# A change to a kernel

A Trainium2 kernel in Tile. Each change is traced through the code before it is run; then its result is given, and at the end why.

## The inputs

From the reference program:

~~~python
D_MODEL = 1024
BATCH = 1
SEQ = 2048
DEPTH = 1
D_MIX = D_MODEL
A_HEAD_DIM = 64
A_HEADS = (D_MIX // 2) // A_HEAD_DIM
A_WIDTH = A_HEADS * A_HEAD_DIM
DILATED_PATTERNS = ((128, 1), (512, 4), (2048, 16))
BLOCK = 128
B_HEADS = 8
QK_NOPE_DIM = 64
QK_ROPE_DIM = 32
V_HEAD_DIM = (D_MIX - A_WIDTH) // B_HEADS
B_WIDTH = B_HEADS * V_HEAD_DIM
Q_LORA_RANK = 256
KV_LORA_RANK = 128
ROPE_THETA = 10000.0
REL_BUCKETS = 32
REL_MAX_DISTANCE = 2048
EPS = 1e-6
IN_SPLITS = (A_WIDTH, A_WIDTH, A_WIDTH, A_WIDTH,
             Q_LORA_RANK, KV_LORA_RANK, QK_ROPE_DIM, B_WIDTH)
IN_COLS = sum(IN_SPLITS)
kernel_name = "hybrid_dilated_swa_mla_gated"
_drawn_inputs = setup_inputs
def setup_inputs(seed: int = 0) -> dict:
    key = jax.random.key(seed)
    ks = jax.random.split(key, 18)
    f32 = jnp.float32
    def nrm(k, shape, scale):
        return jax.random.normal(k, shape, f32) * scale
    def gain(k, shape):
        return 1.0 + 0.05 * jax.random.normal(k, shape, f32)
    x = jax.random.normal(ks[0], (BATCH, SEQ, D_MODEL), f32)
    offsets = jax.random.randint(ks[1], (BATCH, 1), 0, 1024, dtype=jnp.int32)
    positions = (jnp.arange(SEQ, dtype=jnp.int32)[None, :] + offsets).astype(jnp.int32)
    return {
        "x": x,
        "positions": positions,
        "rel_bias": nrm(ks[2], (REL_BUCKETS, A_HEADS), 0.1),
        "norm_gain": gain(ks[3], (DEPTH, D_MODEL)),
        "w_in": nrm(ks[4], (DEPTH, D_MODEL, IN_COLS), D_MODEL ** -0.5),
        "a_q_gain": gain(ks[5], (DEPTH, A_HEAD_DIM)),
        "a_k_gain": gain(ks[6], (DEPTH, A_HEAD_DIM)),
        "q_c_gain": gain(ks[7], (DEPTH, Q_LORA_RANK)),
        "w_uq": nrm(ks[8], (DEPTH, Q_LORA_RANK, B_HEADS * (QK_NOPE_DIM + QK_ROPE_DIM)), Q_LORA_RANK ** -0.5),
        "kv_c_gain": gain(ks[9], (DEPTH, KV_LORA_RANK)),
        "w_ukv": nrm(ks[10], (DEPTH, KV_LORA_RANK, B_HEADS * (QK_NOPE_DIM + V_HEAD_DIM)), KV_LORA_RANK ** -0.5),
        "qn_gain": gain(ks[11], (DEPTH, QK_NOPE_DIM)),
        "qr_gain": gain(ks[12], (DEPTH, QK_ROPE_DIM)),
        "kn_gain": gain(ks[13], (DEPTH, QK_NOPE_DIM)),
        "kr_gain": gain(ks[14], (DEPTH, QK_ROPE_DIM)),
        "w_out": nrm(ks[15], (DEPTH, D_MIX, D_MODEL), D_MIX ** -0.5),
    }
def setup_inputs(seed=0):
    import zlib
    import numpy as np
    out = dict(_drawn_inputs(seed))
    spreads = {}
    factors = {'rel_bias': 8.0,
     'norm_gain': 8.0,
     'a_q_gain': 8.0,
     'a_k_gain': 8.0,
     'q_c_gain': 8.0,
     'kv_c_gain': 8.0,
     'qn_gain': 8.0,
     'qr_gain': 8.0,
     'kn_gain': 8.0,
     'kr_gain': 8.0}
    for name, (base, spread) in spreads.items():
        noise = np.random.default_rng([zlib.crc32(name.encode()), seed]).standard_normal(out[name].shape)
        drawn = base * np.exp(spread * noise) if base else spread * noise
        out[name] = __import__('jax').numpy.asarray(drawn.astype(out[name].dtype))
    for name, factor in factors.items():
        out[name] = (out[name] * factor).astype(out[name].dtype)
    return out
~~~

## The kernel

This version passes the check below. Parts that the changes do not touch are left out, as marked.

~~~python
from contextlib import ExitStack
import numpy as np
import concourse.bass as bass
import concourse.tile as tile
from concourse import mybir
from concourse._compat import with_exitstack
import concourse._compat as _compat
def _warn_once_fixed(msg, *args, **kwargs):
    kwargs.pop("level", None)
    pass
_compat.warn_once_per_call_stack = _warn_once_fixed
_compat.log.warn_once_per_call_stack = _warn_once_fixed
try:
    import concourse.bass as _b
    _b.log.warn_once_per_call_stack = _warn_once_fixed
except Exception:
    pass
F32 = mybir.dt.float32
F32R = mybir.dt.float32r
I32 = mybir.dt.int32
AF = mybir.ActivationFunctionType
OP = mybir.AluOpType
AX = mybir.AxisListType
S = 2048
D = 1024
NB = 16
EPS = 1e-6
NEG = -1e30
TWO_PI_PARTS = (6.28125, 0.00193023681640625, 5.066394805908203e-06, 3.958120942115784e-09,
                1.0231815394945443e-11)
NP = 15
LEAD = 4
EVD = 1
PVD = 2
LAG = 18
B3 = (1,)
# ... lines 37 to 47 stand in the diff
    def __init__(self):
        self.live = []
    def add(self, stages):
        self.live.append(list(stages))
    def tick(self):
        for u in self.live:
            u.pop(0)()
        self.live = [u for u in self.live if u]
    def drain(self):
        while self.live:
            self.tick()
def weave(a, b):
    n, m = len(a), len(b)
    i = j = 0
    while i < n or j < m:
        if j >= m or (i < n and i * m <= j * n):
            a[i]()
            i += 1
        else:
            b[j]()
            j += 1
def f32(ap):
    return ap.bitcast(F32)
@with_exitstack
def hybrid_kernel(ctx: ExitStack, tc: tile.TileContext, x, positions, rel_bias, norm_gain, w_in,
                  a_q_gain, a_k_gain, q_c_gain, w_uq, kv_c_gain, w_ukv, qn_gain, qr_gain,
                  kn_gain, kr_gain, w_out, cmat, ctri, conehot, cinv, out, dbg=None):
    nc = tc.nc
    pe, dve, act, pool, sp = nc.tensor, nc.vector, nc.scalar, nc.gpsimd, nc.sync
    PSUM = bass.MemoryType.PSUM
    DRAM = bass.MemoryType.DRAM
    xv = x[0].rearrange("(b p) d -> p b d", p=128)
    yv = out[0].rearrange("(b p) d -> p b d", p=128)
    w_in = w_in[0].rearrange("(t p) n -> p t n", p=128)
    w_uq = w_uq[0].rearrange("(t p) n -> p t n", p=128)
    w_ukv = w_ukv[0]
    w_out = w_out[0].rearrange("(t p) n -> p t n", p=128)
    cp = ctx.enter_context(tc.tile_pool(name="consts", bufs=1))
    dr = ctx.enter_context(tc.tile_pool(name="dram", bufs=1, space=DRAM))
    qT = dr.tile([2, 4, 128, S], F32, name="qT")
    kT = dr.tile([2, 4, 128, S], F32, name="kT")
# ... lines 89 to 95 stand in the diff
    biasD = dr.tile([8, 128, 640], F32, name="biasD")
    CM = cp.tile([128, 272], F32, name="CM")
    sp.dma_start(CM, cmat)
    ident = CM[:, 0:128]
    D8, R8 = CM[:, 128:136], CM[:, 136:152]
    D32, R32 = CM[:, 152:184], CM[:, 184:188]
    D8b, R8b = CM[:, 188:196], CM[:, 196:212]
    D32b, R32b = CM[:, 212:244], CM[:, 244:248]
    CNT = CM[:, 248:251]
    mhalf = CM[:, 252:272]
    def rstd_pow(dst, src, n):
        pool.tensor_tensor(dst, src, mhalf[:, 0:n], op=OP.pow)
    def bcast_rows(ap, n):
        return bass.AP(tensor=ap.tensor, offset=ap.offset, ap=[[0, 128], [1, n]])
    ST = {n: ExitStack() for n in ("p1", "pz", "ps1", "psz", "pp", "pas", "pa2", "pb0", "pb2", "po1", "po2", "pss", "pso", "psx")}
    def pool_of(n, side, space=None):
        kw = dict(space=space) if space else {}
        return ST[n].enter_context(tc.tile_pool(name=n, bufs=1, side=side, reuse_waits="tile", **kw))
    PZ = pool_of("pz", "right")
    psZ = pool_of("psz", "right", PSUM)
    P1 = pool_of("p1", "left")
    psA = pool_of("ps1", "left", PSUM)
    def xtile(shape, dt=F32):
        return P1.tile(shape, dt, name="xt", tag="xt", bufs=3)
    mm_n = [0]
    def mm_tile():
        mm_n[0] += 1
        if mm_n[0] % 3:
            return psZ.tile([128, 512], F32, name="mz", bufs=2)
        return psA.tile([128, 512], F32, name="mm", bufs=1)
    def tp_tile():
        return psA.tile([128, 4, 128], F32, name="tp", bufs=3)
    deferred = []
    ends = []
    def store(dst, src):
        deferred.append((clock[0] + 1, dst, src))
    def flush(always=False):
        while deferred and (always or deferred[0][0] <= clock[0]):
            _, dst, src = deferred.pop(0)
            act.dma_start(dst, src)
    clock = [0]
    ng = cp.tile([128, 8], F32, name="ng")
    hTh, hTl = {}, {}
    XT, RST = {}, {}
    def x_load(b):
        XT[b] = xtile([128, D])
        sp.dma_start(XT[b], xv[:, b, :])
    def junk_tile():
        return P1.tile([128, 512], mybir.dt.bfloat16, name="junk", bufs=1)
    def h0(b):
        st = P1.tile([128, 4], F32, name="hst", bufs=3)
        for u in range(2):
            act.activation(junk_tile(), XT[b][:, 512 * u:512 * u + 512], AF.Square, accum_out=st[:, 2 * u:2 * u + 1])
        dve.tensor_tensor(st[:, 1:2], st[:, 0:1], st[:, 2:3], op=OP.add)
        dve.tensor_scalar(st[:, 1:2], st[:, 1:2], 1.0 / D, EPS, op0=OP.mult, op1=OP.add)
        rstd_pow(st[:, 2:3], st[:, 1:2], 1)
        RST[b] = st
    def h1(b):
        dve.tensor_scalar(XT[b], XT[b], RST[b][:, 2:3], None, op0=OP.mult)
    def h2(b):
# ... lines 156 to 159 left out
        for u in range(2):
# ... lines 161 to 166 left out
            act.activation(dh, tp, AF.Copy)
# ... lines 168 to 182 left out
    def w_load(n):
# ... lines 184 to 189 left out
        sp.dma_start(r[:, :, :n0], w_in[:, s, c0:c0 + n0])
        if n1:
            sp.dma_start(r[:, :, n0:n0 + n1], w_in[:, s, c1:c1 + n1])
    def w_split(n):
# ... lines 194 to 201 left out
        r = WRAW.pop(n)
        for j in range(2):
            k = 2 * u + j
            wh = WH[key][:, k, :w]
            act.activation(wh, r[:, j, :w], AF.Copy, scale=ng[:, k:k + 1])
            dve.scalar_tensor_tensor(WL[key][:, k, :w], r[:, j, :w], ng[:, k:k + 1], f32(wh),
                                     op0=OP.mult, op1=OP.subtract)
        w_load(n + 2)
    sp.dma_start(ng, norm_gain.rearrange("o (k p) -> p (o k)", p=128))
# ... lines 211 to 215 left out
    pos_i = P1.tile([NB, 128], I32, name="pos_i")
    sp.dma_start(pos_i, positions.rearrange("o (b p) -> (o b) p", p=128))
    invf = P1.tile([128, 16], F32, name="invf")
    sp.dma_start(invf, bcast_rows(cinv, 16))
    gains = {}
    for nm, ap, n in (("qr", qr_gain, 32), ("kr", kr_gain, 32)):
        gains[nm] = P1.tile([128, n], F32, name="g_" + nm)
        sp.dma_start(gains[nm], bcast_rows(ap, n))
    ugain = P1.tile([128, 3], F32, name="ugain")
    sp.dma_start(ugain[:, 0:2], q_c_gain.rearrange("o (k p) -> p (o k)", p=128))
    sp.dma_start(ugain[:, 2:3], kv_c_gain.rearrange("o (k p) -> p (o k)", p=128))
    gcol = P1.tile([128, 6], F32, name="gcol")
    dve.memset(gcol, 1.0)
    for i, ap in enumerate((a_q_gain, a_k_gain, qn_gain, kn_gain)):
        src = bass.AP(tensor=ap.tensor, offset=ap.offset, ap=[[1, 64], [1, 1]])
        sp.dma_start(gcol[0:64, i:i + 1], src)
        if i < 2:
            sp.dma_start(gcol[64:128, i:i + 1], src)
# ... lines 234 to 237 left out
    dve.scalar_tensor_tensor(gcol[:, 4:5], gcol[:, 0:1], 0.125, gcol[:, 1:2], op0=OP.mult, op1=OP.mult)
# ... lines 239 to 242 left out
    def rope_tables():
        a = xtile([128, 4, NB, 16])
        ti = xtile([128, NB, 16], I32)
        pf = P1.tile([128, NB], F32, name="pf")
        pt = P1.tile([NB, 128], F32, name="pt")
        dve.tensor_copy(pt, pos_i)
        tp = tp_tile()[:, 0, :NB]
        pe.transpose(tp, pt, ident[0:NB, 0:NB])
        dve.tensor_copy(pf, tp)
        ang, t1, t2, t3 = (a[:, i] for i in range(4))
        dve.tensor_tensor(ang, pf[:, :, None].to_broadcast([128, NB, 16]),
                          invf[:, None, :].to_broadcast([128, NB, 16]), op=OP.mult)
        dve.tensor_scalar(ti, ang, 0.15915494309189535, None, op0=OP.mult)
        dve.tensor_copy(t1, ti)
        for part in TWO_PI_PARTS:
            dve.scalar_tensor_tensor(ang, t1, -part, ang, op0=OP.mult, op1=OP.add)
        for cmp_op, lim, add in ((OP.is_gt, 3.1415927410125732, -6.283185307179586),
                                 (OP.is_lt, -3.1415927410125732, 6.283185307179586)):
            dve.tensor_scalar(t1, ang, lim, add, op0=cmp_op, op1=OP.mult)
            dve.tensor_add(ang, ang, t1)
        dve.tensor_scalar(ang, ang, 3.1415925, -3.1415925, op0=OP.min, op1=OP.max)
        for nm in "cs":
            tabs[nm] = P1.tile([128, NB, 16], F32, name="tab_" + nm)
# ... lines 266 to 268 left out
        dve.tensor_scalar(tabs["c"], t3, -2.0, 1.0, op0=OP.mult, op1=OP.add)
    uqh = P1.tile([128, 2, 768], F32R, name="uqh")
    uql = P1.tile([128, 2, 768], F32R, name="uql")
    ukh = P1.tile([128, 1024], F32R, name="ukh")
    ukl = P1.tile([128, 1024], F32R, name="ukl")
    def up_weights(u):
# ... lines 275 to 279 left out
        sp.dma_start(r, src)
        g = ugain[:, u:u + 1]
        act.activation(hi, r, AF.Copy, scale=g)
        dve.scalar_tensor_tensor(lo, r, g, f32(hi), op0=OP.mult, op1=OP.subtract)
    relm = P1.tile([33, 8], F32, name="relm")
    def bias_setup():
        dve.memset(relm, NEG)
        sp.dma_start(relm[0:32, :], rel_bias)
    OH = {}
    def bias_oh(i):
        OH[i] = xtile([33, 512])
        sp.dma_start(OH[i], conehot[:, i * 512:(i + 1) * 512])
    def bias_mm(i):
        p = tp_tile().rearrange("p a b -> p (a b)")
        pe.matmul(p[0:8, :], relm, OH[i], start=True, stop=True)
        st = xtile([8, 512])
        act.activation(st, p[0:8, :], AF.Copy)
        store(BV[i], st)
    def bias_rows(i):
        n = 256 if i < 2 else 128
        bv, bd = BV[:], biasD[:]
        sp.dma_start(bass.AP(tensor=bd.tensor, offset=bd.offset + 256 * i, ap=[[81920, 8], [640, 128], [1, n]]),
                     bass.AP(tensor=bv.tensor, offset=bv.offset + 4096 * i + 127, ap=[[512, 8], [-1, 128], [1, n]]))
    cT = P1.tile([128, 8, 3, 128], F32, name="cT")
    krr = P1.tile([128, 8, 32], F32, name="krr")
# ... lines 305 to 313 left out
    def v_hi(nh, src):
        v = P1.tile([128, 5, 2, 64], F32R, name="vst", bufs=2)[:, :nh]
        src = src.rearrange("p (h d) -> p h d", d=64)
        act.activation(v[:, :, 0, :], src, AF.Copy)
        return v, src
    def v_lo(v, src, b, h0_):
        dve.tensor_sub(v[:, :, 1, :], src, f32(v[:, :, 0, :]))
        store(vA[h0_:h0_ + v.shape[1]].rearrange("h (b p) d -> p b h d", p=128)[:, b],
              f32(v.rearrange("p h u d -> p h (u d)")))
    def qraw_tile():
        return P1.tile([128, 256], F32, name="qraw", bufs=5)
    def unit_g0(key, b):
        st = {}
        def s1():
            ps = PS[key, b]
            m = st["m"] = P1.tile([128, 4], F32, name="cst", bufs=3)
            raw = st["raw"] = qraw_tile()
            act.activation(raw, ps[:, :256], AF.Copy)
            st["v"] = v_hi(1, ps[:, 256:320])
            act.activation(junk_tile()[:, :256], raw, AF.Square, accum_out=m[:, 0:1])
        def s2():
            m = st["m"]
            v_lo(*st["v"], b, 0)
            dve.tensor_scalar(m[:, 1:2], m[:, 0:1], 1.0 / 256, EPS, op0=OP.mult, op1=OP.add)
            rstd_pow(m[:, 2:3], m[:, 1:2], 1)
        def s3():
            dve.tensor_scalar(st["raw"], st["raw"], st["m"][:, 2:3], None, op0=OP.mult)
        def s4():
# ... lines 342 to 344 left out
            act.activation(cT[:, b % 8, 0:2, :], tp[:, 0:2, :], AF.Copy)
        return [lambda: mm_tok(key, 320, b), s1, s2, s3, s4]
    def unit_g1(key, b):
        st = {}
        def s1():
            ps = PS[key, b]
            m = st["m"] = P1.tile([128, 8], F32, name="cst1", bufs=3)
            raw = st["raw"] = qraw_tile()
            act.activation(raw[:, :160], ps[:, :160], AF.Copy)
# ... lines 354 to 356 left out
        def s2():
            m = st["m"]
            v_lo(*st["v"], b, 1)
            dve.tensor_tensor(m[:, 2:4], m[:, 0:2], CNT[:, 1:3], op=OP.mult)
            dve.tensor_scalar(m[:, 2:4], m[:, 2:4], EPS, None, op0=OP.add)
            rstd_pow(m[:, 4:6], m[:, 2:4], 2)
        def s3():
            raw, m = st["raw"], st["m"]
            dve.tensor_scalar(raw[:, :128], raw[:, :128], m[:, 4:5], None, op0=OP.mult)
            kr = raw[:, 128:160]
            dve.scalar_tensor_tensor(kr, kr, m[:, 5:6], gains["kr"], op0=OP.mult, op1=OP.mult)
            for i, nm in enumerate("cs"):
                pool.tensor_tensor(raw[:, 160 + 32 * i:192 + 32 * i].rearrange("p (u f) -> p u f", u=2),
                                   kr.rearrange("p (u f) -> p u f", u=2),
                                   tabs[nm][:, b, None, :].to_broadcast([128, 2, 16]), op=OP.mult)
            pool.tensor_tensor(krr[:, b % 8, 0:16], raw[:, 160:176], raw[:, 208:224], op=OP.subtract)
            pool.tensor_tensor(krr[:, b % 8, 16:32], raw[:, 192:208], raw[:, 176:192], op=OP.add)
        def s4():
            tp = tp_tile()
            pe.transpose(tp[:, 0, :], st["raw"][:, 0:128], ident)
            act.activation(cT[:, b % 8, 2, :], tp[:, 0, :], AF.Copy)
        return [lambda: mm_tok(key, 288, b), s1, s2, s3, s4]
    def unit_g2(key, b):
        st = {}
# ... lines 381 to 383 left out
    def unit_qk(key, b, p0, isq):
        st = {}
        def s1():
            raw = st["raw"] = qraw_tile().rearrange("p (h d) -> p h d", d=64)
            sq = st["sq"] = P1.tile([128, 4, 64], F32, name="sq", bufs=2)
            act.activation(raw, PS[key, b][:, :256].rearrange("p (h d) -> p h d", d=64), AF.Copy)
            act.activation(sq, raw, AF.Square)
        def s2():
            m = st["m"] = P1.tile([128, 12], F32, name="qst", bufs=3)
            dve.tensor_reduce(m[:, 0:4], st["sq"], axis=AX.X, op=OP.add)
            dve.tensor_scalar(m[:, 4:8], m[:, 0:4], 1.0 / 64, EPS, op0=OP.mult, op1=OP.add)
            rstd_pow(m[:, 8:12], m[:, 4:8], 4)
        def s3():
            dve.tensor_tensor(st["raw"], st["raw"], st["m"][:, 8:12, None].to_broadcast([128, 4, 64]), op=OP.mult)
        def s4():
            tp = st["tp"] = tp_tile()
# ... lines 400 to 403 left out
            t = P1.tile([128, 2, 2, 128], F32R, name="qst_", bufs=2)
            if isq:
                act.activation(t[:, :, 0, :], tp[:, 0:2, :], AF.Copy, scale=gAcol)
                ends.append(lambda: dve.scalar_tensor_tensor(
                    t[:, :, 1, :], tp[:, 0:2, :], gAcol, f32(t[:, :, 0, :]), op0=OP.mult, op1=OP.subtract))
                for u in range(2):
                    store(qT[u, p0:p0 + 2, :, cols].rearrange("e p c -> p e c"), f32(t[:, :, u, :]))
            else:
                act.activation(t[:, :, 0, :], tp[:, 0:2, :], AF.Copy)
                ends.append(lambda: dve.tensor_sub(t[:, :, 1, :], tp[:, 0:2, :], f32(t[:, :, 0, :])))
                for u in range(2):
                    store(kT[u, p0:p0 + 2].rearrange("e (t d) c -> d (e t) c", t=2)[:, :, cols],
                          f32(t[64 * u:64 * u + 64].rearrange("p e t c -> p (e t) c")))
        return [lambda: mm_tok(key, 256, b), s1, s2, s3, s4]
    def unit_z(key, j, c, row):
        st = {}
        def s0():
            ps = st["ps"] = mm_tile() if P1 is not None else psZ.tile([128, 512], F32, name="mz", bufs=2)
            for k in range(8):
                mm3(ps, WH[key][:, k, j * 128:(j + 1) * 128], WL[key][:, k, j * 128:(j + 1) * 128],
                    hTh[c][:, k, :], hTl[c][:, k, :], k == 0, k == 7)
        def s1():
            t = PZ.tile([128, 512], F32, name="zst", bufs=2)
            act.activation(t, st["ps"], AF.Tanh, scale=0.5)
            dve.scalar_tensor_tensor(t, t, 1.0, st["ps"], op0=OP.add, op1=OP.mult)
            store(GD[row][:, c * 512:(c + 1) * 512], t)
        return [s0, s1]
    def post(b, kind):
        st = {}
        c8 = b % 8
        isq = kind == "q"
        w = 96 if isq else 128
        dst = qB if isq else kB
        def split_c():
            ks = slice(0, 2) if isq else slice(2, 3)
            ch = st["ch"] = P1.tile([128, 2, 128], F32R, name="ch", bufs=1)[:, :ks.stop - ks.start]
            cl = st["cl"] = P1.tile([128, 2, 128], F32R, name="cl", bufs=1)[:, :ks.stop - ks.start]
            act.activation(ch, cT[:, c8, ks, :], AF.Copy)
            st["ks"] = ks
        def split_l():
            dve.tensor_sub(st["cl"], cT[:, c8, st["ks"], :], f32(st["ch"]))
        def up():
            p = st["p"] = [psA.tile([128, 512], F32, name="up", bufs=2) for _ in range(2)]
            for u in range(2):
                if isq:
                    for k in range(2):
                        mm3(p[u][:, :384], st["ch"][:, k, :], st["cl"][:, k, :],
                            uqh[:, k, u * 384:(u + 1) * 384], uql[:, k, u * 384:(u + 1) * 384],
                            k == 0, k == 1)
                else:
                    mm3(p[u], st["ch"][:, 0, :], st["cl"][:, 0, :],
                        ukh[:, u * 512:(u + 1) * 512], ukl[:, u * 512:(u + 1) * 512], True, True)
        def evac():
            st["r"] = P1.tile([128, 1024], F32, name="praw", bufs=3)
            r = st["r"] = st["r"][:, :8 * w].rearrange("p (h d) -> p h d", d=w)
            for u, p in enumerate(st["p"]):
                act.activation(r[:, 4 * u:4 * u + 4, :], p[:, :4 * w].rearrange("p (h d) -> p h d", d=w), AF.Copy)
        def norm():
            r = st["r"]
            sw = 96 if isq else 64
            sq = st["sq"] = P1.tile([128, 8, 96], F32, name="psq", bufs=1)
            act.activation(sq[:, :, :sw], r[:, :, :sw], AF.Square)
        def norm2():
            sq = st["sq"]
            m = st["m"] = P1.tile([128, 48], F32, name="pst", bufs=2)
            dve.tensor_reduce(m[:, 0:8], sq[:, :, 0:64], axis=AX.X, op=OP.add)
            dve.tensor_scalar(m[:, 16:24], m[:, 0:8], 1.0 / 64, EPS, op0=OP.mult, op1=OP.add)
            rstd_pow(m[:, 32:40], m[:, 16:24], 8)
        def norm3():
            sq, m = st["sq"], st["m"]
            dve.tensor_reduce(m[:, 8:16], sq[:, :, 64:96], axis=AX.X, op=OP.add)
            dve.tensor_scalar(m[:, 24:32], m[:, 8:16], 1.0 / 32, EPS, op0=OP.mult, op1=OP.add)
# ... lines 476 to 489 stand in the diff
            dve.tensor_tensor(r[:, :, 0:64], r[:, :, 0:64], m[:, 32:40, None].to_broadcast([128, 8, 64]), op=OP.mult)
            if isq:
                dve.tensor_tensor(r[:, :, 64:96], r[:, :, 64:96],
                                  m[:, 40:48, None].to_broadcast([128, 8, 32]), op=OP.mult)
                dve.tensor_tensor(r[:, :, 64:96], r[:, :, 64:96],
                                  gains["qr"][:, None, :].to_broadcast([128, 8, 32]), op=OP.mult)
        def rope():
            r = st["r"]
            qr = P1.tile([128, 2, 8, 32], F32, name="qrp", bufs=1)
            for i, nm in enumerate("cs"):
                pool.tensor_tensor(qr[:, i].rearrange("p h (u f) -> p h u f", u=2),
                                   r[:, :, 64:96].rearrange("p h (u f) -> p h u f", u=2),
                                   tabs[nm][:, b, None, None, :].to_broadcast([128, 8, 2, 16]), op=OP.mult)
            pool.tensor_tensor(r[:, :, 64:80], qr[:, 0, :, 0:16], qr[:, 1, :, 16:32], op=OP.subtract)
            pool.tensor_tensor(r[:, :, 80:96], qr[:, 1, :, 0:16], qr[:, 0, :, 16:32], op=OP.add)
        def turn():
            for u in range(2):
                sg = P1.tile([96, 4, 128], F32, name="sg", bufs=2)
                tp = tp_tile()
                for i in range(4):
                    pe.transpose(tp[0:96, i, :], st["r"][:, 4 * u + i, 0:96], ident)
                if isq:
                    act.activation(sg, tp[0:96], AF.Copy, scale=gBcol)
                else:
                    act.activation(sg, tp[0:96], AF.Copy)
                store(dst[4 * u:4 * u + 4, :, b * 128:(b + 1) * 128].rearrange("h p c -> p h c"), sg)
        def idle():
            pass
        if isq:
            return [split_c, split_l, up, evac, norm, norm2, norm3, scale, rope, idle, turn]
        return [split_c, split_l, up, evac, norm, vout, lambda: (norm2(), vout2()), idle, scale, turn]
    def idle():
        pass
    main = Pipe()
    bg = Pipe()
    todo_bg = []
    misc = [lambda: up_weights(0), lambda: up_weights(1), lambda: up_weights(2), bias_setup, lambda: bias_oh(0)]
    for i in range(3):
        misc.append(lambda i=i: (bias_oh(i + 1) if i < 2 else None, bias_mm(i)))
    misc += [idle, idle] + [lambda i=i: bias_rows(i) for i in range(3)]
    h1(0)
    h2(0)
    credit = 0.0
    RATE = (0.32, 0.4)
    SPLIT8 = ((), (0,), (), (1,), (), (2,), (), (3,))
    SPLIT4 = ((), (0,), (1, 2), (3,))
    late = []
    for gi, (half, nm) in enumerate(seq):
        key = (half, nm)
        units = []
        if nm[0] == "z":
            zi = int(nm[1])
            for c in (2 * half, 2 * half + 1):
                for j in range(2):
                    units.append(unit_z(key, j, c, 2 * zi + j))
# ... lines 545 to 555 left out
        for i, unit in enumerate(units):
# ... lines 557 to 575 left out
            main.add(unit)
# ... lines 577 to 614 left out
            if credit >= 1 and todo_bg and todo_bg[0][2] <= clock[0]:
                credit -= 1
                kind, b, _ = todo_bg.pop(0)
                bg.add(post(b, kind))
            bg.tick()
            while ends:
                ends.pop(0)()
            if misc and not (nm == "g0" and half == 0):
                misc.pop(0)()
    main.drain()
    assert not ends
    while todo_bg:
        kind, b, _ = todo_bg.pop(0)
        bg.add(post(b, kind))
# ... lines 629 to 636 left out
    P1 = None
# ... lines 638 to 655 left out
    if dbg == "p1":
        return dict(qT=qT, kT=kT, qB=qB, kB=kB, vA=vA, vB=vB, GD=GD)
# ... lines 658 to 668 left out
    def a_load(h):
        H = HD[h]
# ... lines 671 to 673 left out
        sp.dma_start(H["bias"], biasD[h])
        H["QH"] = PAS.tile([128, S], F32R, name="QH", bufs=2)
        for u in range(2):
            sp.dma_start(f32(H["QH"][64 * u:64 * u + 64, :]), qT[0, h // 2, src, :])
        H["K"] = PAS.tile([128, S], F32R, name="K2", bufs=2)
        sp.dma_start(f32(H["K"]), kT[h % 2, h // 2])
    def a_loadl(h):
        H = HD[h]
        H["QL"] = (PA2 if h % 2 else PAS).tile([128, S], F32R, name="QL", bufs=1)
        for u in range(2):
            sp.dma_start(f32(H["QL"][64 * u:64 * u + 64, :]), qT[1, h // 2, 64 * (h % 2):64 * (h % 2) + 64, :])
    def a_loadv(h, w):
        H = HD[h]
        va = vA[h]
        V = H["V", w] = PA2.tile([128, 16, 128], F32R if w < 3 else F32, name=f"V{w}", bufs=1)
        dst = f32(V) if w < 3 else V
        def src(o, ap):
            return bass.AP(tensor=va.tensor, offset=va.offset + o, ap=ap)
        if w == 1:
            sp.dma_start(dst, src(0, [[128, 128], [16384, 16], [1, 128]]))
        elif w == 2:
            sp.dma_start(dst.rearrange("p (n r) d -> p n (r d)", r=4), src(0, [[512, 128], [65536, 4], [1, 512]]))
        else:
            sp.dma_start(dst, src(0, [[2048, 128], [1, 2048]]))
    def next_p():
# ... lines 699 to 701 left out
        return PA2.tile([128, 1024], F32, name="Pr", bufs=NP - 10)
    def next_full(i):
        if i:
            return PB2.tile([128, 1024], F32, name="Pr", bufs=4)
# ... lines 706 to 708 left out
    def s_tile(h, w, m, u):
        H = HD[h]
# ... lines 711 to 717 left out
        ps = psS.tile([128, 2, 256], F32, name="S", bufs=3)
# ... lines 719 to 727 left out
    def s_red(h, w, m, u):
        H = HD[h]
        ps = H.pop(("ps", w, m, u))
        for i in range(2):
# ... lines 732 to 736 left out
            dve.tensor_tensor_reduce(
                out=H["P", w, m][:, n, lo:256], in0=src,
                in1=H["bias"][:, (w - 1) * 256 + lo:w * 256], scale=-1.0, scalar=1e30,
                op0=OP.add, op1=OP.min, accum_out=acc)
    def s_tile3(h, m):
        H = HD[h]
        if m % 4 == 0:
            H["P", 3, m // 4 + 10] = next_p().rearrange("p (n k) -> p n k", n=8)
        ps = psS.tile([128, 2, 256], F32, name="S", bufs=3)
# ... lines 746 to 751 left out
    def s_red3(h, m):
        H = HD[h]
        ps = H.pop(("ps", m))
        for i in range(2):
            b = 2 * m + i
            dve.tensor_tensor_reduce(
                out=H["P", 3, m // 4 + 10][:, b % 8, :], in0=ps[:, i, 128 * i:128 * i + 128],
                in1=H["bias"][:, 512:640], scale=-1.0, scalar=1e30,
                op0=OP.add, op1=OP.min, accum_out=H["m"][3][:, b:b + 1])
    def expand8(src):
        e = PP.tile([128, 16, 8], F32, name="E8", bufs=1)
        EXP.tensor_tensor(e, src[:, :, None].to_broadcast([128, 16, 8]),
                          D8[:, None, :].to_broadcast([128, 16, 8]), op=OP.mult)
        return e.rearrange("p a b -> p (a b)")
    def expand32(src):
        e = PP.tile([128, 4, 4, 32], F32, name="E32", bufs=1)
        EXP.tensor_tensor(e, src[:, :, :, None].to_broadcast([128, 4, 4, 32]),
                          D32[:, None, None, :].to_broadcast([128, 4, 4, 32]), op=OP.mult)
        return e.rearrange("p r n x -> p r (n x)")
    def expand_back(src):
        e8 = PP.tile([128, 16, 8], F32, name="E8", bufs=1).rearrange("p a b -> p (a b)")
        EXP.tensor_tensor(e8.rearrange("p (x b) -> p x b", x=8), src[:, None, :].to_broadcast([128, 8, 16]),
                          D8b[:, :, None].to_broadcast([128, 8, 16]), op=OP.mult)
        e32 = PP.tile([128, 4, 4, 32], F32, name="E32", bufs=1).rearrange("p r n x -> p r (n x)")
        EXP.tensor_tensor(e32.rearrange("p r (x b) -> p r x b", x=32),
                          src.rearrange("p (b r) -> p r b", r=4)[:, :, None, :].to_broadcast([128, 4, 32, 4]),
                          D32b[:, None, :, None].to_broadcast([128, 4, 32, 4]), op=OP.mult)
        return e8, e32
    def m_fwd0(h):
        H = HD[h]
        H["e"] = expand8(H["m"][1]), expand32(H["m"][2])
    def m_fwd1(h):
        H = HD[h]
        e1, e2 = H["e"]
        c = H["c"] = psS.tile([128, 2, 256], F32, name="S", bufs=3)[:, :, 0:16]
# ... lines 787 to 791 left out
        H = HD[h]
# ... lines 793 to 797 left out
    def m_back1(h):
        H = HD[h]
        e1, e2 = H["e"]
        c = H["c"] = psS.tile([128, 2, 256], F32, name="S", bufs=3)[:, :, 0:16]
# ... lines 802 to 805 left out
        H = HD[h]
# ... lines 807 to 811 left out
    def a_exp(h, w, m, ns=range(4)):
        H = HD[h]
        if w == 3 and m // 2 in B3:
            if m % 2 == 0 and (h, m) not in exp_done:
                exp_done.add((h, m))
# ... lines 817 to 820 left out
                dve.tensor_reduce(H["den"][3][:, c], p, axis=AX.X, op=OP.add)
            return
        for n in ns:
            if (h, w, m, n) in exp_done:
                continue
            exp_done.add((h, w, m, n))
# ... lines 827 to 842 left out
    def a_trans(h, w, m, u):
        H = HD[h]
        if w < 3:
            if u == 0:
                H["pt"] = pt_n[0] % 2
                pt_n[0] += 1
                H["PT", w, m] = (PTH[H["pt"]], PTL[H["pt"]])
# ... lines 850 to 863 left out
    def a_evac(h, w, m, u):
        H = HD[h]
        tp, k = H.pop(("tp", w, m, u))
        if w < 3:
            ph, pl = (t[:, 1 + 4 * u:1 + 4 * u + k, :] for t in H["PT", w, m])
            act.activation(ph, tp[:, :k, :], AF.Copy)
            dve.tensor_sub(pl, tp[:, :k, :], f32(ph))
        else:
            t = H["PT", 3, m] = PA2.tile([128, 4, 128], F32, name="PT3", bufs=2)
            act.activation(t, tp, AF.Copy)
    def a_pv(h, w, m):
        H = HD[h]
        o = psO.tile([128, 4, 128], F32, name="O", bufs=2)
        H["O", w, m] = o
        if w == 3:
            for i in range(4):
                b = 4 * m + i
                pe.matmul(o[:, i, :], H["V", 3][:, b, :],
# ... lines 882 to 884 left out
        V = H["V", w]
# ... lines 886 to 893 left out
        for i, (j, kb, rhs, n) in enumerate(todo):
            pe.matmul(o[:, n:n + 2, :], V[:, kb, :], rhs, start=(i == 0),
                      stop=(i >= len(todo) - 2), skip_group_check=True)
    def a_acc(h, w, m):
        H = HD[h]
        if w == 1 and m == 0:
            H["acc"] = PA2.tile([128, S], F32, name="acc", bufs=2)
        acc, o = H["acc"], H["O", w, m]
        o = o.rearrange("p a b -> p (a b)")
        if w == 1:
            act.activation(acc[:, 512 * m:512 * m + 512], o, AF.Copy)
        elif w == 2:
            a = view(acc, 2)[:, m, :]
            dve.tensor_tensor(a, o, a, op=OP.add)
        else:
            a = view(acc, 3)[:, 4 * m:4 * m + 4, :]
            dve.tensor_tensor(a, o.rearrange("p (r a) -> p r a", r=4), a, op=OP.add)
    def a_den0(h):
        H = HD[h]
        e8 = PP.tile([128, 16, 8], F32, name="E8", bufs=1).rearrange("p a b -> p (a b)")
        EXP.tensor_tensor(e8.rearrange("p (x b) -> p x b", x=8), H["den"][3][:, None, :].to_broadcast([128, 8, 16]),
                          D8b[:, :, None].to_broadcast([128, 8, 16]), op=OP.mult)
        e32 = PP.tile([128, 4, 4, 32], F32, name="E32", bufs=1).rearrange("p r n x -> p r (n x)")
        EXP.tensor_tensor(e32.rearrange("p n (x r) -> p n x r", x=32),
                          H["den"][2].rearrange("p r n -> p n r")[:, :, None, :].to_broadcast([128, 4, 32, 4]),
                          D32b[:, None, :, None].to_broadcast([128, 4, 32, 4]), op=OP.mult)
        H["e"] = e8, e32
    def a_den1(h):
        H = HD[h]
        e8, e32 = H["e"]
        c = H["c"] = psS.tile([128, 2, 256], F32, name="S", bufs=3)[:, 0, 0:16]
        pe.matmul(c, e8, R8b, start=True, stop=False, skip_group_check=True)
        for n in range(4):
            pe.matmul(c[:, 4 * n:4 * n + 4], e32[:, n, :], R32b, start=False, stop=False, skip_group_check=True)
        pe.matmul(c, ident, H["den"][1], start=False, stop=True, skip_group_check=True)
    def a_den2(h):
        H = HD[h]
        H["rden"] = PA2.tile([128, 16], F32, name="rden", bufs=2)
        dve.reciprocal(H["rden"], H["c"])
    def a_shift(h):
        H = HD[h]
        H["bot"] = PA2.tile([64, S], F32, name="bot", bufs=1)
        sp.dma_start(H["bot"], H["acc"][64:128, :])
        H["g"] = PA2.tile([64, S], F32, name="gA_", bufs=1)
        sp.dma_start(H["g"], GD[h // 2][64 * (h % 2):64 * (h % 2) + 64, :])
    def a_out(h, m):
        H = HD[h]
        s = slice(512 * m, 512 * m + 512)
        tp = psS.tile([128, 4, 128], F32, name="T", bufs=3)
# ... lines 943 to 945 left out
    def a_out2(h, m):
        H = HD[h]
        s = slice(512 * m, 512 * m + 512)
        tp = H["tp", "out"]
        g = H["g"][:, s]
        dve.tensor_tensor(g, tp[0:64].rearrange("p a b -> p (a b)"), g, op=OP.mult)
        o = H["bot"][:, s]
        (dve if h == 7 else pool).tensor_tensor(o, H["acc"][0:64, s], o, op=OP.add)
        pool.tensor_tensor(o, o, g, op=OP.mult)
    def a_store(h):
        sp.dma_start(mixD[h], HD[h]["bot"])
# ... lines 957 to 1037 left out
    PB0 = PB2 = PO1 = PO2 = None
    WO, MX = {}, {}
    def o_raw(k):
        return (PO1 if k < 4 else PO2).tile([128, D], F32, name="oraw", bufs=1 if k < 4 else 2)
    def o_w(k):
        p = PO1 if k < 4 else PO2
        hi = p.tile([128, D], F32R, name=f"woh{k}")
        lo = p.tile([128, D], F32R, name=f"wol{k}")
        r = o_raw(k)
        sp.dma_start(r, w_out[:, k, :])
        act.activation(hi, r, AF.Copy)
        pool.tensor_sub(lo, r, f32(hi))
        WO[k] = hi, lo
    def o_mix(c, k):
        if c == 0 and k < 3:
            hi = PO1.tile([128, 512], F32R, name=f"mh{k}")
            lo = PO1.tile([128, 512], F32R, name=f"ml{k}")
        else:
            hi = PO2.tile([128, 512], F32R, name="mh", bufs=12)
            lo = PO2.tile([128, 512], F32R, name="ml", bufs=12)
        r = PO1.tile([128, 512], F32, name="mraw1") if c == 0 and k < 3 else PO2.tile([128, 512], F32, name="mraw", bufs=2)
        for e in range(2):
            sp.dma_start(r[64 * e:64 * e + 64, :], mixD[2 * k + e][:, 512 * c:512 * c + 512])
        dve.tensor_scalar(hi, r, 0.5, None, op0=OP.mult)
        dve.scalar_tensor_tensor(lo, r, 0.5, f32(hi), op0=OP.mult, op1=OP.subtract)
        MX[c, k] = hi, lo
    def o_mm(b, k):
        c, o = divmod(b, 4)
        if k == 0:
            XO[b] = PO2.tile([128, D], F32, name="xo", bufs=4)
            sp.dma_start(XO[b], xv[:, b, :])
            PSO[b] = [psX.tile([128, 512], F32, name="po", bufs=8) for _ in range(2)]
        lh, ll = (t[:, o * 128:(o + 1) * 128] for t in MX[c, k])
        for u in range(2):
            s = slice(512 * u, 512 * u + 512)
            mm3(PSO[b][u], lh, ll, WO[k][0][:, s], WO[k][1][:, s], k == 0, k == 7)
    def o_end(b):
        for u in range(2):
            s = slice(512 * u, 512 * u + 512)
            dve.tensor_tensor(XO[b][:, s], PSO[b][u], XO[b][:, s], op=OP.add)
            sp.dma_start(yv[:, b, s], XO[b][:, s])
    XO, PSO = {}, {}
    def b_raw(h, which, u):
        H = HB[h]
        r = PB0.tile([96, 512], F32, name="qkraw", bufs=4)
        sp.dma_start(r, (kB if which == "k" else qB)[h, :, 512 * u:512 * u + 512])
        H["raw", which, u] = r
    def b_split(h, which, u):
        H = HB[h]
        if u == 0:
            p = PB2 if h % 2 else PB0
            H[which, "h"] = p.tile([96, S], F32R, name=which + "Bh", bufs=1)
            H[which, "l"] = p.tile([96, S], F32R, name=which + "Bl", bufs=1)
        rv = H.pop(("raw", which, u))
        hi, lo = (H[which, t][:, 512 * u:512 * u + 512] for t in "hl")
        pool.tensor_scalar(hi, rv, 1.0, None, op0=OP.mult)
        pool.tensor_sub(lo, rv, f32(hi))
# ... lines 1095 to 1102 stand in the diff
        sp.dma_start(H["g"], GD[4 + h // 2][64 * (h % 2):64 * (h % 2) + 64, :])
    def p_part(h, c, d, col, n):
        return HB[h]["P", c, d][col // 1024][:, col % 1024:col % 1024 + n]
    def b_s(h, c, d, pc):
        H = HB[h]
        i = 4 * c + d
        if pc == 0:
            H["P", c, d] = []
            H["ms", c, d] = PP.tile([128, 8], F32, name="msB", bufs=7)
        if pc % 2 == 0:
            if pc < c:
                p = next_full(pc // 2)
            elif (h, c) == (0, 0):
                if d % 2 == 0:
                    H["P0"] = next_full(0)
                p = H["P0"][:, 512 * (d % 2):512 * (d % 2) + 512]
            else:
                p = PB2.tile([128, 512], F32, name="Ph", bufs=8)
            H["P", c, d].append(p)
        diag = pc == c
        n = 128 * (d + 1) if diag else 512
        nm = max(n, 256)
        ps = psS.tile([128, 512], F32, name="S", bufs=3)
        q = slice(128 * i, 128 * i + 128)
        k = slice(512 * pc, 512 * pc + nm)
        pe.matmul(ps[:, :nm], H["q", "h"][:, q], H["k", "h"][:, k], start=True, stop=False)
        pe.matmul(ps[:, :nm], H["q", "h"][:, q], H["k", "l"][:, k], start=False, stop=False)
        pe.matmul(ps[:, :nm], H["q", "l"][:, q], H["k", "h"][:, k], start=False, stop=True)
        in1 = TRI[:, 512 - n:512] if diag else zero.to_broadcast([128, 512])
        ms = H["ms", c, d]
        dve.tensor_tensor_reduce(out=p_part(h, c, d, 512 * pc, n), in0=ps[:, :n], in1=in1,
                                 scale=-SCALE_B, scalar=ms[:, pc - 1:pc] if pc else 1e30, op0=OP.add, op1=OP.min,
                                 accum_out=ms[:, pc:pc + 1])
    def b_exp(h, c, d):
        H = HB[h]
        ms = H["ms", c, d]
        n = 512 * c + 128 * (d + 1)
        b = ms[:, c:c + 1]
        if d == 0:
            H["den", c] = PP.tile([128, 2, 4], F32, name="denB", bufs=3)
        for i, t in enumerate(H["P", c, d]):
            t = t[:, :min(n - 1024 * i, 1024)]
            act.activation(t, t, AF.Exp, bias=b, scale=-1.0, accum_out=H["den", c][:, i, d:d + 1])
    def b_t(h, c, j):
        H = HB[h]
        d0 = max(0, j - 4 * c)
# ... lines 1149 to 1171 stand in the diff
        den = H["den", c]
        if c > 1:
            dve.tensor_tensor(rd, den[:, 0, :], den[:, 1, :], op=OP.add)
            dve.reciprocal(rd, rd)
        else:
            dve.reciprocal(rd, den[:, 0, :])
        tp = psS.tile([128, 4, 128], F32, name="T", bufs=3)
        for d in range(4):
            pe.transpose(tp[:, d, :], rd[:, d:d + 1].to_broadcast([128, 128]), ident)
# ... lines 1181 to 1199 stand in the diff
    def b_pre(h):
        ws = [(w, u) for w in "kq" for u in range(4)]
        out = []
        for i, (w, u) in enumerate(ws):
            def f(i=i, w=w, u=u):
                for j in (range(3) if i == 0 else (i + 2,)):
                    if j < 8:
                        b_raw(h, *ws[j])
                b_split(h, w, u)
            out.append(f)
        return out
    def b_blocks_s(h, c):
        out = []
        for d in range(4):
            for pc in range(c + 1):
                def f(d=d, pc=pc):
                    b_s(h, c, d, pc)
                    if pc == c:
                        b_exp(h, c, d)
                out.append(f)
        return out
    def b_blocks_p(h, c):
        nj = 4 * c + 4
        out = []
        for j in range(nj):
            def f(j=j):
                b_t(h, c, j)
                if j >= 2 and j % 2 == 0:
                    b_pv(h, c, j - 2)
                if j == nj - 1:
                    b_pv(h, c, nj - 2)
                    b_out(h, c)
            out.append(f)
        return out
    def b_side_s(h):
        side = {}
        if h < 7:
            for i, f in enumerate(b_pre(h + 1)):
                side.setdefault((12 if h else SIDE0) + 2 * i, []).append(f)
            side.setdefault(29 if h else 37, []).append(lambda: b_loadv(h + 1))
            side.setdefault(31 if h else 38, []).append(lambda: b_loadg(h + 1))
        return side
    for h in range(8):
        nxt = []
        if h + 2 < 8:
            nxt, after = lead(h + 2, LEAD)
        if h == 7:
            ps = seq_p(h)
            weave(ps[:CUT7], rest)
            ST["pas"].close()
            PB0 = pool_of("pb0", "left")
            TRI = PB0.tile([128, 512], F32, name="TRI")
            sp.dma_start(TRI, ctri)
            weave(ps[CUT7:], b_pre(0) + [lambda: b_loadv(0)] + b_blocks_s(0, 0))
            break
        weave(seq_p(h), rest + nxt)
        rest = after if h + 2 < 8 else []
    weave(tail(7), b_blocks_s(0, 1))
    ST["pa2"].close()
    if dbg == "pA":
# ... lines 1260 to 1267 stand in the diff
    b_loadg(0)
    s_all = [f for h in range(8) for c in range(4) for f in b_blocks_s(h, c)]
    p_all = [(h, c, j, f) for h in range(8) for c in range(4) for j, f in enumerate(b_blocks_p(h, c))]
    side = {}
    for h in range(7):
        for k, fs in b_side_s(h).items():
            side[40 * h + k] = fs
    late = [f for k in range(4) for f in (lambda k=k: o_w(k), lambda k=k: o_mix(0, k))][:7]
    ns = 12
    for i, (h, c, j, f) in enumerate(p_all):
        while ns < min(i + LAG, len(s_all)):
            for g in side.get(ns, ()):
                g()
            s_all[ns]()
            ns += 1
        f()
        if h and (c, j) == (0, 3):
            act.dma_start(mixD[7 + h], HB[h - 1]["g"])
        if (h, c, j) == (6, 3, 15):
            ST["pb0"].close()
            PO1 = pool_of("po1", "left")
        if h == 7 and late and j % 2:
            late.pop(0)()
    ST["pb2"].close()
    ST["pso"].close()
    ST["pss"].close()
    if dbg == "pB":
        return dict(mixA=mixD[:8], mixB=mixD[8:])
    PO2 = pool_of("po2", "right")
    psX = pool_of("psx", "left", PSUM)
    o_mix(0, 3)
    for k in range(4, 8):
        o_w(k)
        o_mix(0, k)
    for k in range(4):
        for b in range(4):
            o_mm(b, k)
    for b in range(4):
        for k in range(4, 8):
            o_mm(b, k)
        o_end(b)
        o_mix(1, 2 * b)
        o_mix(1, 2 * b + 1)
    for b in range(4, 16):
        c, o = divmod(b, 4)
        for k in range(8):
            o_mm(b, k)
            if c < 3 and k in (2, 5):
                o_mix(c + 1, 2 * o + (k == 5))
        o_end(b)
    for n in ("psx", "po2", "po1", "pp"):
        ST[n].close()
def _constants():
    p = np.arange(128)
# ... lines 1322 to 1367 left out
~~~

## The check

Each version is built for the chip and then run in the instruction-level simulator with its race detector on. The run must end, and the outputs must be finite and agree with the reference within bounds. A version can fail by a data race, a semaphore race, a deadlock, NaN or inf, wrong values, a read of memory that it has not written, or a refusal by the build. The simulator fills memory that was never written with NaN and refuses most reads of bytes that still belong to an earlier tile. Tile gives a tile its slot at its first write; tiles of one tag take their slots in the order in which the code first writes them, while other ready work may be reordered; a deadlock over slots is found when the kernel is built.

## Change 1, to the kernel above

~~~diff
--- before.py
+++ after.py
@@ -37,11 +37,10 @@
 LDS = 6
 EXA = 2
 ZC = 8
-OBP = False
-GRP = False
 SIDE0 = 22
 CUT7 = 15
-NPT = 4
+NPT = 6
+EVB = (0, 1)
 SCALE_B = 96.0 ** -0.5
 QA0, KA0, VA0, ZA0, CQ0, CKV0, KR0, ZB0 = 0, 512, 1024, 1536, 2048, 2304, 2432, 2464
 class Pipe:
@@ -89,7 +88,7 @@
     qB = dr.tile([8, 96, S], F32, name="qB")
     kB = dr.tile([8, 96, S], F32, name="kB")
     vA = dr.tile([8, S, 128], F32, name="vA")
-    vB = dr.tile([8, S, 128], F32, name="vB")
+    vB = dr.tile([8, S, 64], F32, name="vB")
     GD = [dr.tile([128, S], F32, name=f"GD{i}") for i in range(8)]
     mixD = [dr.tile([64, S], F32, name=f"mixD{i}") for i in range(16)]
     BV = dr.tile([3, 8, 512], F32, name="BV")
@@ -476,14 +475,11 @@
             rstd_pow(m[:, 40:48], m[:, 24:32], 8)
         def vout():
             r = st["r"]
-            vs = P1.tile([128, 8, 2, 64], F32R, name="vs", bufs=1)
-            st["vs"] = vs
-            act.activation(vs[:, :, 0, :], r[:, :, 64:128], AF.Copy)
+            vs = st["vs"] = P1.tile([128, 8, 64], F32, name="vs", bufs=1)
+            act.activation(vs, r[:, :, 64:128], AF.Copy)
         def vout2():
             r, vs = st["r"], st["vs"]
-            dve.tensor_sub(vs[:, :, 1, :], r[:, :, 64:128], f32(vs[:, :, 0, :]))
-            store(vB[:].rearrange("h (b p) d -> p b h d", p=128)[:, b],
-                         f32(vs.rearrange("p h u d -> p h (u d)")))
+            store(vB[:].rearrange("h (b p) d -> p b h d", p=128)[:, b], vs)
             pool.tensor_copy(r[:, :, 64:96], krr[:, c8, None, :].to_broadcast([128, 8, 32]))
         def scale():
             r, m = st["r"], st["m"]
@@ -1095,8 +1091,8 @@
     def b_loadv(h):
         H = HB[h]
         va = vB[h]
-        H["V"] = (PB2 if h % 2 else PB0).tile([128, 16, 128], F32R, name="VB", bufs=1)
-        sp.dma_start(f32(H["V"]), va.rearrange("(j p) d -> p j d", p=128))
+        H["V"] = (PB2 if h % 2 else PB0).tile([128, 16, 64], F32, name="VB", bufs=1)
+        sp.dma_start(H["V"], va.rearrange("(j p) d -> p j d", p=128))
     def b_loadg(h):
         H = HB[h]
         H["g"] = PB2.tile([64, S], F32, name="gB_", bufs=2)
@@ -1149,23 +1145,21 @@
         tp = psS.tile([128, 4, 128], F32, name="T", bufs=3)
         for d in range(d0, 4):
             pe.transpose(tp[:, d, :], p_part(h, c, d, 128 * j, 128), ident)
-        ph = PB2.tile([128, 4, 128], F32R, name="phB", bufs=NPT)
-        pl = PB2.tile([128, 4, 128], F32R, name="plB", bufs=NPT)
-        act.activation(ph[:, d0:, :], tp[:, d0:, :], AF.Copy)
-        dve.tensor_sub(pl[:, d0:, :], tp[:, d0:, :], f32(ph[:, d0:, :]))
-        H["pt", c, j] = (ph, pl, d0)
+        pt = PB2.tile([128, 4, 128], F32, name="ptB", bufs=NPT)
+        if EVB[(h * 5 + c * 3 + j) % len(EVB)]:
+            dve.tensor_copy(pt[:, d0:, :], tp[:, d0:, :])
+        else:
+            act.activation(pt[:, d0:, :], tp[:, d0:, :], AF.Copy)
+        H["pt", c, j] = pt, d0
     def b_pv(h, c, j):
         H = HB[h]
         if j == 0:
             H["O", c] = psO.tile([128, 4, 128], F32, name="O", bufs=2)
         V, o = H["V"], H["O", c]
-        pts = [(j + e, *H.pop(("pt", c, j + e))) for e in range(2)]
-        for k, ph, pl, d0 in pts:
-            pe.matmul(o[:, d0:, :], V[:, k, :], ph[:, d0:, :], start=(k == 0), stop=False,
-                      skip_group_check=True)
-        for k, ph, pl, d0 in pts:
-            pe.matmul(o[:, d0:, :], V[:, k, :], pl[:, d0:, :], start=False, stop=(k == 4 * c + 3),
-                      skip_group_check=True)
+        for e in range(2):
+            pt, d0 = H.pop(("pt", c, j + e))
+            pe.matmul(o[64 * e:64 * e + 64, d0:, :], V[:, j + e, :], pt[:, d0:, :], start=(j == 0),
+                      stop=(j == 4 * c + 2), skip_group_check=True)
     def b_out(h, c):
         H = HB[h]
         rd = PB2.tile([128, 4], F32, name="rdB", bufs=2)
@@ -1181,19 +1175,9 @@
         o = H["O", c]
         ob = PB2.tile([64, 4, 128], F32, name="obB", bufs=1)
         act.activation(ob, o[64:128], AF.Copy)
-        if OBP:
-            ot = PB2.tile([64, 4, 128], F32, name="otB", bufs=1)
-            act.activation(ot, o[0:64], AF.Copy)
-            pool.tensor_tensor(ob, ot, ob, op=OP.add)
-        else:
-            dve.tensor_tensor(ob, o[0:64], ob, op=OP.add)
+        dve.tensor_tensor(ob, o[0:64], ob, op=OP.add)
         gv = H["g"][:, 512 * c:512 * c + 512].rearrange("p (d q) -> p d q", d=4)
-        if GRP:
-            gr = PB2.tile([64, 4, 128], F32, name="grB", bufs=1)
-            act.activation(gr, tp[0:64], AF.Copy)
-            pool.tensor_tensor(gv, gr, gv, op=OP.mult)
-        else:
-            dve.tensor_tensor(gv, tp[0:64], gv, op=OP.mult)
+        dve.tensor_tensor(gv, tp[0:64], gv, op=OP.mult)
         pool.tensor_tensor(gv, ob, gv, op=OP.mult)
         if (h, c) == (7, 3):
             sp.dma_start(mixD[15], H["g"])
@@ -1260,8 +1244,7 @@
         return dict(mixA=mixD[:8])
     PB2 = pool_of("pb2", "right")
     for n, shape, k, dt in (("rdB", [128, 4], 2, F32), ("obB", [64, 4, 128], 1, F32),
-                            ("Ph", [128, 512], 8, F32), ("phB", [128, 4, 128], NPT, F32R),
-                            ("plB", [128, 4, 128], NPT, F32R), ("Pr", [128, 1024], 4, F32)):
+                            ("Ph", [128, 512], 8, F32), ("ptB", [128, 4, 128], NPT, F32), ("Pr", [128, 1024], 4, F32)):
         PB2.tile(shape, dt, name=n, bufs=k)
     TRI = PB2.tile([128, 512], F32, name="TRI2")
     sp.dma_start(TRI, ctri)
~~~

### Trace

1. The diff, in order.
   - Constants: `OBP` and `GRP` go, `NPT` becomes 6, `EVB = (0, 1)` is new.
   - DRAM `vB` goes from [8, S, 128] to [8, S, 64].
   - `vout`/`vout2`: `vs` becomes [128, 8, 64] F32 with no low half, and it is stored directly.
   - `b_loadv`: tag `VB` becomes [128, 16, 64] F32.
   - `b_t`: tags `phB` and `plB` are replaced by `ptB`, evacuated by either VectorE or ScalarE.
   - `b_pv`: four matmuls over 128 output partitions become two, on `o[64 * e:64 * e + 64, d0:, :]`, with `start=(j == 0)`.
   - `b_out`: the disabled branches are removed.
   - The tile declarations after `PB2 = pool_of("pb2", "right")` name `ptB` instead of the pair.

2. Constants. Do any uses of `OBP` or `GRP` remain? Both of their printed uses, in `b_out`, are deleted by the diff. `EVB` is defined at module level before `b_t` runs. With `(h * 5 + c * 3 + j) % 2`, block (0,0,0) gives 0, so ScalarE; (0,0,1) gives 1, so VectorE; (7,3,15) gives 35+9+15 = 59, so 1. The index stays within the two entries.

3. Path of V into DRAM. `vout` writes `vs` [128, 8, 64] from `r[:, :, 64:128]`, which is 64 columns per head of width `w` = 128. `vout2` stores it to `vB[:].rearrange("h (b p) d -> p b h d", p=128)[:, b]`, of shape [128, 8, 64], so the shapes match. Can the next block's `vout` overwrite the single `vs` slot before the deferred DMA reads it? The store is recorded in `deferred` and issued by a later `flush`. `vs` keeps `bufs=1`, and `vout` followed by `vout2` two stages later is the same chain as before. Tile orders the slot reuse behind the reader, and only the tile's width changed. The `flush` call sites are left out, but the diff does not move any stage.

4. Load of V. `va.rearrange("(j p) d -> p j d", p=128)` on [2048, 64] gives [128, 16, 64], equal to the new `VB`. Each 64-element row is written once per token by step 3, over 16 blocks. No column of `vB` is read that nobody writes. Sizes: `VB` drops from 8192 to 4096 bytes per partition, `vs` from 4096 to 2048, and the probability tiles from 4·2·2048 = 16384 to 6·2048 = 12288. Everything shrinks, so space is not at issue.

5. `b_t`. The transposes write `tp[:, d, :]` for d from `d0` to 3, and the copy reads `tp[:, d0:, :]` into `pt[:, d0:, :]`. `b_pv` reads the same range of `pt`. Both engines may read PSUM and write SBUF. Slots: `b_blocks_p` calls `b_t(j)` and then, at even j, `b_pv(j - 2)`, so tiles j-2, j-1 and j are live, three of six. For the last block, j = nj-1, `b_pv(nj - 2)` pops the last two. No tile waits for a slot held for ever.

6. `b_pv` operands. The stationary `V[:, j + e, :]` is [128, 64] F32 and the moving `pt[:, d0:, :]` is [128, up to 512] F32. With 64 output columns, the output has 64 partitions, starting at 0 or 64, which are legal column tile starts according to the Trainium skill's TensorE page. The output is at most 512 fp32, one bank. Dtypes agree, both F32.

7. Do the two start flags clear each other? At j = 0, e=0 starts on partitions 0-63 (quadrants 0 and 1) and e=1 on partitions 64-127 (quadrants 2 and 3). The skill's PSUM page says `first_mm` clears the bits of the bank only on the quadrants that the output touches, and groups in different quadrants are independent. The second start therefore leaves the first sum alone.

8. Does each half cover all four query blocks that `b_out` reads? `d0 = max(0, j - 4 * c)` is evaluated for the key block itself.
   - c = 3: j=0 and j=1 both give d0 = 0, so the start matmuls write `o[0:64, 0:4]` and `o[64:128, 0:4]`. The last pair, blocks 14 and 15, has d0 = 2 and 3 and accumulates on written columns. Full.
   - c = 1: blocks 0 and 1 both give 0. Full.
   - c = 0: block 0 gives d0 = 0 and writes `o[0:64, 0:4, :]`. Block 1 gives d0 = 1 and writes `o[64:128, 1:4, :]`. Then `b_pv(h, 0, 2)` handles block 2 with d0 = 2 into partitions 0-63 and block 3 with d0 = 3 into partitions 64-127.
   
   So for c = 0 no matmul ever writes `o[64:128, 0, :]`: 64 partitions by 128 fp32 columns. This follows from causality: query block 0 attends only to key block 0, an even block.

9. Does the old code share this? There the k=0 matmul used a 128-column `V` and wrote `o[:, 0:, :]` over all 128 partitions, so the whole tile was initialised. The new split removes that coverage.

10. Is the hole read? `b_out` runs `act.activation(ob, o[64:128], AF.Copy)` with no column restriction, so it reads `o[64:128, 0, :]` for c = 0. Does anything fill it first? `H["O", c] = psO.tile(...)` at j = 0 only allocates, and no memset of `o` is printed in `b_pv` or `b_out`, which are complete. `start=True` clears bits and not data, so it supplies no zero either. The `O` tag has two slots in `psO`, which phase A's `a_pv` used through `H["O", w, m]`, so the physical bytes still carry an earlier tile's values. The simulator refuses such a read.

11. How soon does it happen? The first is `b_out(0, 0)`, at the end of p_all's first four blocks. It depends on no schedule: the missing write does not exist in any order. It recurs for each of the eight heads at c = 0.

12. Remaining `b_out` hunks. `dve.tensor_tensor(ob, o[0:64], ob, op=OP.add)` takes one PSUM input, and `gv` with `tp[0:64]` also one. `ob` starts at partition 0, like `o[0:64]`. These are the branches that ran already with both flags False.

13. Weighing. Shapes, space, slots, start flags and operand rules all close. The open fault is the unwritten upper half of query block 0 for c = 0, read by the first `b_out`. It is certain on every schedule and comes before any output comparison. NaN or wrong values would be the symptom only if the stale read were allowed. The forecast is a refused read of bytes this tile never wrote.

Verdict before the run: it reads memory that it has not written, or goes out of bounds (chance of passing: 3 in 100).

### Result

The version read memory that it had not written, or went out of bounds.

~~~text
RuntimeError: Attempt to read data for psum tensor O_12994 (id: 932) accessed memory that's potentially conflicting with
  - O_12779 (line 872, id: 904)
~~~

## Trying a fix

Steps 8 and 10 found this fault: `O_12994` is the `O` tile of `b_pv(0, 0, 0)`, and `O_12779` is the tile of `a_pv` (line 872) whose bytes lie in the unwritten `o[64:128, 0, :]`. At `c == 0`, `b_out` has to supply zero there.

~~~diff
--- before.py
+++ after.py
@@ -1175,5 +1175,8 @@
         o = H["O", c]
         ob = PB2.tile([64, 4, 128], F32, name="obB", bufs=1)
-        act.activation(ob, o[64:128], AF.Copy)
+        lo = 0 if c else 1
+        if lo:
+            dve.memset(ob[:, 0:lo, :], 0.0)
+        act.activation(ob[:, lo:, :], o[64:128, lo:, :], AF.Copy)
         dve.tensor_tensor(ob, o[0:64], ob, op=OP.add)
         gv = H["g"][:, 512 * c:512 * c + 512].rearrange("p (d q) -> p d q", d=4)
~~~

For `c == 0` the upper half is read only in columns 1 to 3, which block 1 writes with its start flag. The memset supplies zero for column 0 of `ob`, so the add keeps the sum of key block 0. For `c > 0` both first blocks have `d0` = 0. No tile or byte is added; Tile orders the two writes before the add. The remaining risk is a fault in later heads or values that the stopped run never reached. Chance of passing: 90 in 100.

The patched version passed the check.

The pass confirms that the unwritten upper half of query block 0 was the only fault that this check meets; the patched version was not run on a chip. The patch cures it: `b_out` no longer reads those bytes, and the added term is a true zero. It gives up no part of the change, at the cost of one small `dve.memset` per head. `b_out` is the only printed reader of this `O` tile, so no other place needs mending.

## Why change 1 failed

The rule that decides the case comes from the stated check: the simulator refuses most reads of bytes that still belong to an earlier tile, this one included. A start flag does not help, since it clears bits and leaves data alone.

In the old code, block 0's matmul used a 128-column `V` with `d0` = 0 and so wrote all 128 partitions. That protected the same read.

A chip would be harmed: the Trainium skill's PSUM page says that unwritten bytes keep old data, and `b_out` would add them to the first 128 queries of each head.

The trace in hindsight. Step 8 decided it by evaluating `d0` for odd blocks at c = 0; step 9 named the lost coverage, and step 10 found the unrestricted read. The result settles step 10's question whether anything fills the hole: the bytes still belonged to an earlier `O` tile. The patched version passed with the start flags and the partition split untouched, which bears out steps 6 and 7 for this check.

Step 3 is false in a detail. It says "`vout` followed by `vout2` two stages later"; in the returned list `vout` is followed directly by `lambda: (norm2(), vout2())`, one stage later. The step also says "only the tile's width changed", but the diff changes the type of `vs` from F32R to F32 and drops VectorE's write of the low half as well. Its conclusion does not depend on either.

The sizes in step 4, the slots in step 5 and the index 59 in step 2 recount correctly.

To carry over. When an accumulation is split over partition halves by even and odd blocks and the blocks are causally trimmed, list the columns each half writes for the smallest c and compare them with what the reader takes from that half. A start flag does not fill columns that its matmul skips.
